# A change to a kernel

A Trainium2 kernel in raw Bass. Each change is traced through the code before it is run; then its result is given, and at the end why.

## The inputs

From the reference program:

~~~python
D_MODEL = 1024
BATCH = 1
SEQ = 512
DEPTH = 1
DEC_BATCH = 8
DEC_SEQ = 1
PAST_LEN = 4096
PAGE_SIZE = 128
W_CONF = D_MODEL // 2
CONF_K = 31
POOL_WINDOWS = (2, 4, 8, 16)
N_POOL_GROUPS = 4
W_POOL = D_MODEL // 2
POOL_GW = W_POOL // N_POOL_GROUPS
POOL_OUT_GW = D_MODEL // N_POOL_GROUPS
POOL_BUF = 15
W_SC = D_MODEL // 2
SC_K = 3
N_BRANCH = 3
SPLIT_SIZES = (W_CONF, W_CONF, W_POOL, W_SC, W_SC, W_SC, D_MODEL, D_MODEL, D_MODEL)
D_IN = 2 * W_CONF + W_POOL + 3 * W_SC + N_BRANCH * D_MODEL
N_GROUPS = 4
EXP_PER_GROUP = 4
N_EXPERTS = N_GROUPS * EXP_PER_GROUP
TOP_K_INNER = 2
D_FF_EXPERT = D_MODEL // 2
EPS = 1e-6
kernel_name = "hybrid_conv_pool_shortconv_hmoe_step"
~~~

The reference program's inputs, by name, type and shape:

~~~text
x_prompt: float32 [1, 512, 1024]
x_sample: float32 [8, 1, 1024]
state_conf: float32 [1, 8, 30, 512]
state_pool: float32 [1, 8, 15, 512]
state_sconv: float32 [1, 8, 2, 512]
c_prompt: float32 [1, 1024]
c_sample: float32 [8, 1024]
w_ada: float32 [1, 1024, 6144]
b_ada: float32 [1, 6144]
norm1_g: float32 [1, 1024]
norm2_g: float32 [1, 1024]
final_g: float32 [1024]
w_in: float32 [1, 1024, 6144]
conf_dw: float32 [1, 31, 512]
conf_dw_b: float32 [1, 512]
conf_ln_g: float32 [1, 512]
conf_ln_b: float32 [1, 512]
conf_pw: float32 [1, 512, 1024]
pool_w: float32 [1, 4, 128, 256]
pool_scale: float32 [1, 1024]
sc_dw: float32 [1, 3, 512]
sc_out: float32 [1, 512, 1024]
w_o: float32 [1, 1024, 1024]
router_g: float32 [1, 1024, 4]
router_g_b: float32 [1, 4]
router_e: float32 [1, 1024, 16]
router_e_b: float32 [1, 16]
exp_w1: float32 [1, 16, 1024, 512]
exp_w3: float32 [1, 16, 1024, 512]
exp_w2: float32 [1, 16, 512, 1024]
~~~

## The kernel

This version passes the check below. Parts that the changes do not touch are left out, as marked.

~~~python
from contextlib import ExitStack
import numpy as np
import concourse.bass as bass
from concourse import mybir
ALU = mybir.AluOpType
ACT = mybir.ActivationFunctionType
AX = mybir.AxisListType
F32 = mybir.dt.float32
F32R = mybir.dt.float32r
BF16 = mybir.dt.bfloat16
I32 = mybir.dt.int32
P = 128
D = 1024
KD = D // P
NP = 512
ND = 8
NT = NP + ND
HT = NT // 2
NTILE = NP // P + 1
W = D // 2
KW = W // P
# ... lines 22 to 24 left out
PB = 15
# ... lines 26 to 28 left out
NE = NG * EG
# ... lines 30 to 32 left out
COLS = 512
G_ADA = 6 * D // COLS
G_IN = DIN // COLS
RAW = 6
# ... lines 37 to 54 stand in the diff
N_WO = N_MIX + 9
N_EXP = N_WO + 8
MAX_TILES = NE + 2 * NT // P
# ... lines 58 to 64 stand in the diff
MERGE_ORDER = (4, 5, 6, 7, 0, 1, 2, 3)
R_TAPS, R_STAPS, R_CB, R_LG, R_LB, R_N1, R_PS = 0, 31, 34, 35, 36, 37, 39
R_BIAS = 41
N_PARAM = 45
def trunk_step(nc, x_prompt, x_sample, state_conf, state_pool, state_sconv, c_prompt, c_sample, w_ada,
# ... lines 70 to 76 left out
    with ctx:
        def sb(name, shape, dt=F32):
            return ctx.enter_context(nc.sbuf_tensor(name, shape, dt))
        def sem(name):
            return ctx.enter_context(nc.semaphore(name))
# ... lines 82 to 84 left out
        hT_hi = sb("hT_hi", [P, KD, NT], F32R)
# ... lines 86 to 88 left out
        pT = sb("pT", [P, KW, N_PARAM])
# ... lines 90 to 94 left out
        scaleT = sb("scaleT", [P, KD, ND + 1])
        shiftT = sb("shiftT", [P, KD, ND + 1])
        ident = sb("ident", [P, P])
        ones_w = sb("ones_w", [P, P])
        before = sb("before", [P, P], BF16)
# ... lines 100 to 104 left out
        c_pad = small[:, 0:16 * KD].rearrange("p (k s) -> p k s", k=KD)
# ... lines 106 to 117 left out
        ps = ctx.enter_context(nc.psum_tensor("ps", [P, 8, 512], F32))
# ... lines 119 to 128 left out
        def raw_place(n, turn=None):
            if n < N_APART:
                count, step = 1, TURN // RAW
                place, ready = nat_place[n], apart_ready[n]
            elif n < N_EXP:
                m = n - N_APART
                count, step = m // RAW + 1, TURN // RAW
                place = raw[:, m % RAW, :]
                ready = raw_ready[m % RAW]
            else:
                c, base = n - N_EXP, N_EXP - N_APART
                if c % TURN < RAW:
                    s = (base + c % TURN) % RAW
                    place, ready = raw[:, s, :], raw_ready[s]
                    count = (base - s + RAW - 1) // RAW + c // TURN + 1
                else:
                    place, ready = more_raw[c % TURN - RAW], more_ready[c % TURN - RAW]
                    count = c // TURN + 1
# ... lines 147 to 152 left out
        x_in = carve(region_a, 0, NTILE, D)
# ... lines 154 to 158 left out
        params = carve(region_a, 9216, W)[0:N_PARAM]
        zeros = carve(region_a, 7168, D)
        dec_in = carve(region_a, 8192, KD, ND)
        xsT = carve(region_a, 8256, KD, ND)
        mod_rest = region_a[0:ND + 1, 8320:8320 + 3 * D]
        gates = carve(region_a, 0, 3 * KD, NT)
# ... lines 165 to 169 left out
        more_raw = [region_a[:, at:at + QUARTER] for at in range(7168, 12288, QUARTER)]
        mod = region_b[0:C_LO + 16, 0:2 * D]
        xnT = carve(region_b, 4280, KD, NP)
# ... lines 173 to 179 stand in the diff
        ub = carve(region_b, 4280, KW, UB)
        pooled = carve(region_b, 6420, KW, NT)
        uc = carve(region_b, 8500, KW, UC)
        sbr = carve(region_b, 10588, KW, NT)
        squares = carve(region_b, 0, KW, NT)
        rstdT = carve(region_b, 4280, NT)
# ... lines 186 to 209 left out
        tmp_a = sb("tmp_a", [P, UB])
        tmp_b = sb("tmp_b", [P, UB])
        sig = pooled[:, 2:4, :]
        rcount = sb("rcount", [P, 16])
        begun = carve(tmp_a, 0, CHOICES, LISTED + 1)
        in_tile = carve(tmp_a, 260, CHOICES * LISTED // 2).bitcast(BF16).rearrange("p (c m) -> p c m", m=LISTED)
        tile_parts = carve(tmp_b, 0, CHOICES * LISTED).bitcast(BF16).rearrange("p (c a m) -> p c a m", a=2, m=LISTED)
        tile_start = carve(tmp_b, 260, LISTED + 1)
        from_last = late_raw[5][:, 0:NTILE * P]
        ld_c = sem("ld_c")
        ld_x = sem("ld_x")
# ... lines 221 to 227 stand in the diff
        fold_ready = sem("fold_ready")
        act_warm = sem("act_warm")
        ld_states = sem("ld_states")
# ... lines 231 to 241 left out
        raw_ready = [sem(f"raw_ready{s}") for s in range(RAW)]
        more_ready = [sem(f"more_ready{s}") for s in range(TURN - RAW)]
        hi_done = sem("hi_done")
        lo_done = sem("lo_done")
# ... lines 246 to 249 left out
        hT_hi_done = sem("hT_hi_done")
        hT_lo_done = sem("hT_lo_done")
# ... lines 252 to 258 left out
        mod_ready = sem("mod_ready")
        modT_done = sem("modT_done")
        scaleT_ready = sem("scaleT_ready")
        ssq_ready = sem("ssq_ready")
# ... lines 263 to 265 left out
        xT_done = sem("xT_done")
        xT_out = sem("xT_out")
        hT_sum = sem("hT_sum")
# ... lines 269 to 272 left out
        conv_ready = sem("conv_ready")
# ... lines 274 to 282 left out
        va_lo_done = sem("va_lo_done")
        mix_done = sem("mix_done")
        tail_ready = sem("tail_ready")
# ... lines 286 to 291 stand in the diff
        h2T_done = sem("h2T_done")
        h2T_ready = sem("h2T_ready")
        logit_done = sem("logit_done")
# ... lines 295 to 401 left out
        def _(sp):
            ada_v = w_ada[0].rearrange("(k p) n -> p k n", p=P)
# ... lines 404 to 407 left out
            def load(n, k, src):
                place, ready, _ = raw_place(n)
                sp.dma_start(place.rearrange("p (k n) -> p k n", k=k), src).then_inc(ready, 16)
            def quarter(n):
# ... lines 412 to 444 stand in the diff
                    sp.dma_start(mod_dram, mod_rest).then_inc(mod_stored, 16)
            def free(n):
                if n - RAW == N_MIX:
                    sp.wait_ge(mix_done, 11)
                else:
                    sp.wait_ge(hi_done, splits(n - RAW))
                    sp.wait_ge(lo_done, splits(n - RAW))
            free(N_MIX)
# ... lines 453 to 465 left out
            def turn_free(c, j):
                if j is not None:
                    sp.wait_ge(hi_done, TURN * j + (splits(N_EXP + c) - TURN))
                    sp.wait_ge(lo_done, TURN * j + (splits(N_EXP + c) - TURN))
# ... lines 470 to 498 left out
            def gap_load(h):
                g, q = G_ADA - 1 - h // 4, 2 * (h % 4)
                sp.dma_start(gap_place[h].rearrange("p (k n) -> p k n", k=2), ada_v[:, q:q + 2, g * COLS:(g + 1) * COLS]).then_inc(nat_ready[h], 16)
# ... lines 502 to 517 left out
            sp.wait_ge(gap_used, 4 * G_GAP)
# ... lines 519 to 533 left out
        def _(pe):
# ... lines 535 to 549 left out
            def ada_quarter(n, bank):
                q = n % 4
                pe.wait_ge(lo_done, n + 1)
                hi, lo = split_weights(n, 2)
                for k in range(2):
                    kk = 2 * q + k
                    pe.matmul(ps[0:C_LO + 16, bank, :], cT[:, kk, :], hi[:, k, :], start=(kk == 0), stop=False)
                    m = pe.matmul(ps[0:C_LO + 16, bank, :], cT[:, kk, :], lo[:, k, :], start=False, stop=(kk == KD - 1))
                m.then_inc(quarter_used, 1)
            def turn_x(k, bank):
                for i in range(NP // P):
                    t = pe.transpose(ps[:, bank, i * P:(i + 1) * P], x_in[:, i, k * P:(k + 1) * P], ident[:, :])
                t.then_inc(xT_done, 1)
            def turn_params():
# ... lines 564 to 574 stand in the diff
                if part < 2:
                    for c in range(2):
                        for h in range(2):
                            o = 240 * c + 120 * h
                            pe.transpose(ps[:, 5, o:o + 120], conf_raw[0:120, h, (2 * part + c) * P:(2 * part + c + 1) * P], ident[0:120, 0:120])
                        t = pe.transpose(ps[:, 5, 480 + 16 * c:496 + 16 * c], sconv_raw[0:16, (2 * part + c) * P:(2 * part + c + 1) * P], ident[0:16, 0:16])
                else:
                    for c in range(KW):
# ... lines 583 to 636 stand in the diff
                hi, lo = split_weights(n, 2)
# ... lines 638 to 644 stand in the diff
                for k in range(2):
                    kk = 2 * q + k
                    if g == 0 and m == 0:
                        pe.wait_ge(hT_lo_done, kk + 2 + kk // 4)
                    first, final = kk == 0, kk == KD - 1
                    for w, x, start, stop in ((hi, hT_hi, first, False), (hi, hT_lo, False, False), (lo, hT_hi, False, final)):
                        for h in range(2):
                            mm = pe.matmul(ps[:, 2 * m + h, 0:HT], w[:, k, ms], x[:, kk, h * HT:(h + 1) * HT], start=start, stop=stop)
                if m == 3:
# ... lines 654 to 674 stand in the diff
                    if g - G_HEAD < 3:
                        turn_states(g - G_HEAD)
                for q in range(4):
                    if kind == "a":
                        ada_quarter(4 * i + q, 4)
                    else:
                        for m in range(4):
                            z_part(g, q, m)
            unit = [0]
            def next_set():
                s = unit[0] % 4
                pe.wait_ge(set_free[s], 1 + G_IN + unit[0] // 4)
                unit[0] += 1
                return s
            def product(s, lhs, rhs, n):
                for k in range(n):
                    for h in range(2):
                        mm = pe.matmul(ps[:, 2 * s + h, 0:HT], lhs(k), rhs(k)[:, h * HT:(h + 1) * HT], start=(k == 0), stop=(k == n - 1))
                return mm.then_inc(mix_done, 1)
            def raw_weights(n, k):
# ... lines 695 to 702 stand in the diff
                t = pe.transpose(ps[0:23, 2 * s + 1, c * P:(c + 1) * P], ub[:, c, UB - 23:UB], ident[:, :])
            t.then_inc(mix_done, 1)
            s = next_set()
            pe.wait_ge(branch_c, KW)
            for c in range(KW):
                t = pe.transpose(ps[0:10, 2 * s, c * P:(c + 1) * P], uc[:, c, UC - 10:UC], ident[:, :])
# ... lines 709 to 716 left out
            for t in range(2 * KD):
# ... lines 718 to 720 left out
                if t % 2 == 0:
                    pe.wait_ge(lo_done, splits(n))
                s = next_set()
                w_h, w_l = split_weights(n, KW)
                for k in range(KW):
                    kk = k + (KW if t < KD else 0)
# ... lines 727 to 732 left out
            def w_o_part(out, i, q, k, w):
                n = rows(i)
                hi, lo = w
                kk = MERGE_ORDER[2 * q + k]
                x = (hT_hi[:, kk, i * P:i * P + n], hT_lo[:, kk, i * P:i * P + n])
                return three(out, x, (hi[:, k, :], lo[:, k, :]), q == 0 and k == 0, q == 3 and k == 1)
            for q in range(4):
                pe.wait_ge(lo_done, splits(N_WO + q))
# ... lines 741 to 748 left out
            def w_o_tile(i):
                if i >= 2:
                    pe.wait_ge(t_ready, i - 1)
                for q in range(4):
                    pe.wait_ge(lo_done, splits(N_WO + 4 + q))
# ... lines 754 to 773 left out
            pe.wait_ge(ld_router, 64)
            gap_at = [0]
            def gap_products(count):
# ... lines 777 to 783 stand in the diff
                        mm.then_inc(gap_used, 1)
                gap_at[0] += count
            for i in range(NTILE + 2):
# ... lines 787 to 828 left out
            def up(c, j, bank, x=(xgT_hi, xgT_lo), quarters=range(4)):
                for q in quarters:
                    n = N_EXP + c + q
                    pe.wait_ge(lo_done, TURN * j + splits(n))
                    hi, lo = split_weights(n, 2)
                    for k in range(2):
                        kk = 2 * q + k
                        mm = three(ps[:, bank, :], (x[0][:, kk, :], x[1][:, kk, :]), (hi[:, k, :], lo[:, k, :]), kk == 0, kk == KD - 1)
                    mm.then_inc(quarter_used, 1)
            def down(c, j):
                for q in range(KF):
                    n = N_EXP + c + q
                    pe.wait_ge(lo_done, TURN * j + splits(n))
# ... lines 842 to 927 left out
        def _(act):
            steps = [0]
            def link(ins):
                steps[0] += 1
                ins.then_inc(act_step, 1)
                act.wait_ge(act_step, steps[0])
            def hi(n, turn=None):
                place, ready, count = raw_place(n, turn)
                act.wait_ge(ready, count)
                if splits(n) > SPLIT or turn is not None:
                    act.wait_ge(quarter_used, splits(n) - SPLIT if turn is None else turn * TURN + (splits(n) - SPLIT))
                act.activation(w_hi[:, split_slot(n), :], place, ACT.Copy).then_inc(hi_done, 1)
            act.wait_ge(ld_c, 32)
            act.activation(c_raw[0:ND + 1, :], c_raw[0:ND + 1, :], ACT.Silu).then_inc(silu_c_ready, 1)
            for dst, src in row_loads:
                act.dma_start(dst, src).then_inc(ld_rows, 16)
            act.wait_ge(turned_out, 1)
# ... lines 945 to 955 stand in the diff
                    act.wait_ge(ssq_ready, n)
                act.activation(square_junk[0:rows(i), :], x_in[0:rows(i), i, :], ACT.Square, accum_out=sums[0:rows(i), 0, i:i + 1]).then_inc(ssq_ready, 1)
# ... lines 958 to 964 stand in the diff
                act.wait_ge(hT_raw, half + 1)
# ... lines 966 to 992 stand in the diff
            act.dma_start(rbias[:, 0:NG], router_g_b[0].partition_broadcast(P)).then_inc(ld_router, 16)
            act.dma_start(rbias[:, NG:NR], router_e_b[0].partition_broadcast(P)).then_inc(ld_router, 16)
            act.dma_start(conf_s[0, :, 0:CK - 2, :], state_conf[0, :, 1:CK - 1, :]).then_inc(out_stored, 16)
# ... lines 996 to 1002 stand in the diff
                elif kind == "z" and g == 10:
                    act.wait_ge(mod_stored, 16)
                for m in range(4):
# ... lines 1006 to 1008 left out
                    if g == 0:
                        act.activation(split(ua[:, m, CK - 1:UA]), halves(m), ACT.Copy).then_inc(set_free[m], 1)
# ... lines 1011 to 1014 left out
                    elif g == 2:
                        act.activation(split(ub[:, m, PB:UB]), halves(m), ACT.Copy).then_inc(set_free[m], 1)
                    elif g == 3:
                        act.activation(split(uc[:, m, SK - 1:UC]), halves(m), ACT.Copy).then_inc(set_free[m], 1)
                    elif g == 4:
                        act.activation(split(sbr[:, m, :]), halves(m), ACT.Copy).then_inc(set_free[m], 1)
# ... lines 1021 to 1024 left out
            act.wait_ge(quarter_used, splits(N_MIX - 1))
            for c in range(KW):
                act.wait_ge(branch_c, c + 1)
                act.activation(hT_hi[:, KW + c, :], sbr[:, c, :], ACT.Copy).then_inc(sbr_hi_done, 1)
            hi(N_MIX + 1)
            act.wait_ge(mix_done, 3)
            act.activation(tail[0:38, 0, :], ps[0:38, 2, :], ACT.Copy).then_inc(tail_ready, 1)
            act.activation(tail[0:23, 1, :], ps[0:23, 3, :], ACT.Copy).then_inc(set_free[1], 1)
            act.activation(tail[0:10, 2, :], ps[0:10, 4, :], ACT.Copy).then_inc(set_free[2], 1)
# ... lines 1034 to 1047 left out
            act.activation(tmp_b[:, 0:NT], tmp_a[:, 0:NT], ACT.Sqrt).then_inc(root_ready, 1)
            for c in range(KW + 1):
                if c < KW:
                    act.wait_ge(normed, c + 1)
                    act.activation(va[:, c, :], va[:, c, :], ACT.Silu, bias=pT[:, c, R_LB:R_LB + 1], scale=pT[:, c, R_LG:R_LG + 1]).then_inc(branch_a, 1)
                if c:
                    act.wait_ge(branch_a, c)
                    act.activation(hT_hi[:, c - 1, :], va[:, c - 1, :], ACT.Copy).then_inc(va_hi_done, 1)
            for q in range(5, 9):
                hi(N_MIX + q)
            for p, j in enumerate(MERGE_ORDER):
# ... lines 1059 to 1061 left out
                act.activation(hT_hi[:, j, :], gates[:, KD + j, :], ACT.Copy).then_inc(m_hi_done, 1)
# ... lines 1063 to 1082 left out
            def squares_of(i):
                n = rows(i)
                act.wait_ge(x1_ready, i + 1)
                act.activation(sq_row[0:n, :], x1[0:n, i, :], ACT.Square, accum_out=sums[0:n, 0, i:i + 1]).then_inc(ssq_ready, 1)
# ... lines 1087 to 1119 left out
            act.activation(g2_rows[:, COLS:D], ps[0:ND + 1, 6, :], ACT.Copy).then_inc(g2_out, 1)
# ... lines 1121 to 1124 left out
            def turned_rows_out(j):
                act.wait_ge(xgT_done, j + 1)
                act.activation(xgT_hi, ps[:, 2:4, :].rearrange("p b (k t) -> p (b k) t", k=4), ACT.Copy).then_inc(xgT_hi_done, 1)
            def y_out(jm, used):
                act.wait_ge(quarter_used, used)
                act.wait_ge(y_stored, jm * 16 + 1)
                act.activation(split(y_t), ps[:, 4:6, :], ACT.Copy).then_inc(y_out_done, 1)
# ... lines 1132 to 1134 left out
            def turned_product_out(j):
                act.wait_ge(actT_done, j + 1)
                act.activation(actT_hi, ps[:, 6, :].rearrange("p (k t) -> p k t", k=KF), ACT.Copy).then_inc(actT_hi_done, 1)
# ... lines 1138 to 1141 left out
            act.activation(first_hi[:, 0:4, :], ps[:, 2, :].rearrange("p (k t) -> p k t", k=4), ACT.Copy).then_inc(first_half_hi, 1)
            act.wait_ge(xgT_done, 1)
            act.activation(first_hi[:, 4:8, :], ps[:, 3, :].rearrange("p (k t) -> p k t", k=4), ACT.Copy).then_inc(xgT_hi_done, 1)
            act.wait_ge(gap_used, 4 * G_GAP)
            act.activation(g2_rows[:, 0:COLS], ps[0:ND + 1, 4, :], ACT.Copy).then_inc(g2_out, 1)
# ... lines 1147 to 1175 left out
            act.wait_ge(lo_done, TURN * last + splits(N_EXP + 5))
            act.activation(from_last[:, 0:NP], ps[:, 0, :], ACT.Copy).then_inc(from_last_ready, 1)
            act.activation(from_last[:, NP:], ps[:, 2, 0:P], ACT.Copy).then_inc(from_last_ready, 1)
            def scale_first(i):
                n = rows(i)
                act.wait_ge(yg_ready[END_EARLY.index(i)][0], 16)
                act.activation(yg[i][0][0:n, :], yg[i][0][0:n, :], ACT.Copy, scale=share_part[0:n, 0, i:i + 1]).then_inc(yg_scaled, 1)
            act.wait_ge(lo_done, TURN * last + splits(N_EXP + 4))
            act.wait_ge(slots_ready, 1)
            scale_first(0)
            for i in range(1, 4):
                for k in range(2):
                    act.activation(diag[:, 2 * (i - 1) + k, :], ident[:, :], ACT.Copy, scale=share_part[:, k, i:i + 1]).then_inc(diag_ready, 1)
# ... lines 1189 to 1191 left out
            for h in range(2):
                act.activation(y_t[:, h * COLS:(h + 1) * COLS], ps[:, 4 + h, :], ACT.Copy).then_inc(y_out_done, 1)
            act.activation(sums[:, 2, 0:1], sums[:, 1, 0:1], ACT.Sqrt)
            for p, t in enumerate(END_ORDER):
                n = rows(t)
                act.wait_ge(x2_ready, p + 1)
                act.activation(sq_row[0:n, :], x1[0:n, t, :], ACT.Square, accum_out=sums[0:n, 0, NTILE + t:NTILE + t + 1]).then_inc(ssq_ready, 1)
# ... lines 1199 to 1202 left out
        def _(pool):
            pool.memset(ident[:, :], 0.0).then_inc(pool_chain, 1)
            pool.memset(before[:, :], 1.0).then_inc(pool_chain, 1)
            pool.memset(ones_w[:, :], 1.0 / W).then_inc(pool_chain, 1)
# ... lines 1207 to 1215 left out
            def branch_rest(first, branch, hi_ready, signal):
                for c in range(KW):
                    pool.wait_ge(hi_ready, c + 1)
                    pool.tensor_tensor(hT_lo[:, first + c, :], branch[:, c, :], hT_hi[:, first + c, :].bitcast(F32), ALU.subtract).then_inc(signal, 1)
# ... lines 1220 to 1256 left out
            for i in (0, 4, 1, 2, 3):
                n = rows(i)
                if i == 4:
                    pool.wait_ge(lo_done, TURN * last + splits(N_EXP + 3))
# ... lines 1261 to 1265 left out
        def _(dve):
            steps = [0]
            def link(ins, signal=None, value=0):
                if signal is None:
                    steps[0] += 1
                ins.then_inc(dve_step if signal is None else signal, 1)
                dve.wait_ge(dve_step if signal is None else signal, steps[0] if signal is None else value)
# ... lines 1273 to 1290 left out
            def lo(n, turn=None):
                count = splits(n) if turn is None else turn * TURN + splits(n)
                dve.wait_ge(hi_done, count)
                rest(w_lo[:, split_slot(n), :], raw_place(n)[0], w_hi[:, split_slot(n), :]).then_inc(lo_done, 1)
            dve.memset(cT[:, :, 16:C_LO].bitcast(F32), 0.0)
            link(dve.memset(small[:, :], 0.0))
            dve.wait_ge(turned, 1)
            link(dve.tensor_copy(c_pad[:, :, 0:ND + 1], ps[:, 0, 0:9 * KD].rearrange("p (k s) -> p k s", s=9)), turned_out, 1)
            dve.wait_ge(cT_split, 1)
            rest(cT[:, :, C_LO:C_LO + 16], c_pad, cT[:, :, 0:16]).then_inc(cT_split, 1)
            dve.tensor_tensor(fold[:, :], ident[0:C_LO + 16, 0:ND + 1], ident[0:C_LO + 16, C_LO:C_LO + ND + 1], ALU.add).then_inc(fold_ready, 1)
            def mod_group(g):
# ... lines 1303 to 1324 stand in the diff
                    dve.tensor_copy(confT[:, 2 * part:2 * part + 2, :, :].rearrange("p c s r -> p (c s r)"), ps[:, 5, 0:480])
                    dve.tensor_copy(sconvT[:, 2 * part:2 * part + 2, :, :].rearrange("p c s r -> p (c s r)"), ps[:, 5, 480:512])
                else:
                    dve.tensor_copy(poolT[:, :, :, :], ps[:, 5, 0:480].rearrange("p (c s r) -> p c s r", c=KW, s=ND))
            def mean_squares():
                dve.wait_ge(ssq_ready, NTILE)
                dve.tensor_scalar(sums[:, 1, 0:NTILE], sums[:, 0, 0:NTILE], 1.0 / D, EPS, ALU.mult, ALU.add).then_inc(ms_ready, 1)
# ... lines 1332 to 1342 stand in the diff
                ks = slice(4 * half, 4 * half + 4)
                link(dve.tensor_tensor(dec_in[:, ks, :], xsT[:, ks, :], scaleT[:, ks, 0:ND], ALU.mult))
                dve.tensor_tensor(dec_in[:, ks, :], dec_in[:, ks, :], shiftT[:, ks, 0:ND], ALU.add).then_inc(hT_raw, 1)
            def sampled_rest(half):
                ks = slice(4 * half, 4 * half + 4)
                dve.wait_ge(hT_hi_done, 5 * half + 1)
# ... lines 1349 to 1400 stand in the diff
            dve.wait_ge(ld_mod, 16)
            def glu():
                for m in range(4):
                    dve.wait_ge(set_free[m], 1 + 2)
                    dve.tensor_tensor(ua[:, m, CK - 1:UA], ua[:, m, CK - 1:UA], sig[:, m % 2, :], ALU.mult).then_inc(z_dve, 1)
            def taps(t):
                for c in range(KW):
                    w = pT[:, c, R_TAPS + t:R_TAPS + t + 1]
                    if t:
                        dve.wait_ge(conv_step, KW * (t - 1) + c + 1)
                        dve.scalar_tensor_tensor(va[:, c, 0:NP], ua[:, c, t:t + NP], w, va[:, c, 0:NP], ALU.mult, ALU.add).then_inc(conv_step, 1)
                    else:
                        dve.wait_ge(z_dve, c + 1)
                        dve.tensor_scalar(va[:, c, 0:NP], ua[:, c, 0:NP], w, pT[:, c, R_CB:R_CB + 1], ALU.mult, ALU.add).then_inc(conv_step, 1)
            def conv_sampled():
# ... lines 1416 to 1424 left out
                dve.tensor_tensor(va_d, va_d, pT[:, :, R_CB:R_CB + 1].broadcast_to([P, KW, ND]), ALU.add).then_inc(conv_ready, 1)
            def pooling(g):
                w = WINDOWS[g]
                dve.wait_ge(set_free[g], 1 + 3)
                src, n = ub[:, g, 0:PB + NP], 1
                for dst in (tmp_a, tmp_b, tmp_a, tmp_b)[:g + 1]:
                    at = 2 * n - 1
                    link(dve.tensor_tensor(dst[:, at:PB + NP], src[:, at:PB + NP], src[:, at - n:PB + NP - n], ALU.add))
                    src, n = dst, 2 * n
# ... lines 1434 to 1459 left out
            for n in range(N_HEAD + 6, N_MIX):
# ... lines 1461 to 1467 left out
                if n % 4 == 0 and ITEMS[n // 4 - 1][0] == "a":
                    if ITEMS[n // 4 - 1][1] - G_HEAD < 3:
                        states_out(ITEMS[n // 4 - 1][1] - G_HEAD)
                    mod_group(ITEMS[n // 4 - 1][1])
                if 11 <= q < 11 + CK:
                    taps(q - 11)
                elif q == 11 + CK:
                    conv_sampled()
                elif 11 + CK < q <= 11 + CK + len(WINDOWS):
# ... lines 1477 to 1484 stand in the diff
            def unit(n):
                dve.wait_ge(*unit_done(n))
                return n % 4
            def free_at(n):
                return 1 + G_IN + n // 4 + 1
            for j in range(KD):
                s = unit(3 + j)
                dve.scalar_tensor_tensor(split(gates[:, KD + j, :]), halves(s), pT[:, j % 4, R_PS + j // 4:R_PS + j // 4 + 1], split(gates[:, KD + j, :]), ALU.mult, ALU.mult).then_inc(set_free[s], 1)
# ... lines 1493 to 1495 left out
            dve.tensor_copy(tmp_a[:, 0:NT], tmp_b[:, 0:NT]).then_inc(ms_ready, 1)
# ... lines 1497 to 1500 left out
            def merged_rest(p):
                dve.wait_ge(m_hi_done, p + 1)
                j = MERGE_ORDER[p]
                rest(hT_lo[:, j, :], gates[:, KD + j, :], hT_hi[:, j, :]).then_inc(m_lo_done, 1)
# ... lines 1505 to 1510 left out
            for c in range(KW):
                if c in (0, 3):
                    merge(c // 3)
                dve.tensor_tensor(va[:, c, :], va[:, c, :], rstdT, ALU.mult).then_inc(normed, 1)
# ... lines 1515 to 1542 left out
            def row_means(i, col, n_ssq, n_root):
                n = rows(i)
                dve.wait_ge(ssq_ready, n_ssq)
# ... lines 1546 to 1622 left out
            dve.tensor_tensor(gdiff, glog, group_max.broadcast_to(T5), ALU.subtract).then_inc(diff_ready, 1)
# ... lines 1624 to 1627 left out
            dve.tensor_tensor(first_row, first_slot[:, :, None].broadcast_to([P, NTILE, P]),
                              first_no[:, None, :].broadcast_to([P, NTILE, P]), ALU.is_equal).then_inc(first_marked, 1)
            for one, oh in ((one_a, onehot[:, 0]), (one_b, onehot[:, 1])):
                dve.tensor_tensor(oh.rearrange("p t (g j) -> p t g j", g=NG), gone[:, :, :, None].broadcast_to([P, NTILE, NG, EG]),
                                  one[:, :, None, :].broadcast_to([P, NTILE, NG, EG]), ALU.mult).then_inc(onehots_ready, 1)
# ... lines 1633 to 1635 left out
            count, tiles = ps[:, 7, NTILE * NE:(NTILE + 1) * NE], tiles16[:, 8:]
# ... lines 1637 to 1639 left out
            src = tiles16
            for s, dst in ((1, scan_a), (2, scan_b), (4, scan_a), (8, scan_b)):
                link(dve.tensor_tensor(dst[:, 8:], src[:, 8:], src[:, 8 - s:8 - s + NE], ALU.add))
                src = dst
# ... lines 1644 to 1671 left out
            for k in range(2):
                cs = slice(k * NTILE, (k + 1) * NTILE)
# ... lines 1674 to 1743 left out
            for p in range(NTILE + 2):
                if p < NTILE:
                    i, bank = END_ORDER[p], END_BANK[p]
# ... lines 1747 to 1779 left out
~~~

## The check

Each version is built for the chip and then run in the instruction-level simulator with its race detector on. The run must end, and the outputs must be finite and agree with the reference within bounds. A version can fail by a data race, a semaphore race, a deadlock, NaN or inf, wrong values, a read of memory that it has not written, or a refusal by the build. The simulator fills memory that was never written with NaN and refuses most reads of bytes that still belong to an earlier tile.

## Change 1, to the kernel above

~~~diff
--- before.py
+++ after.py
@@ -37,18 +37,19 @@
 SPLIT = 4
 QUARTER = 1024
 TURN = 12
-G_SPLIT = 2
+G_WHOLE = 2
 G_HEAD = 4
 G_GAP = 2
-ITEMS = [("a", g) for g in range(G_SPLIT)] + [("z", 0), ("z", 1)]
+HEAD_GROUPS = [g for g in range(G_HEAD) if g != G_WHOLE]
+ITEMS = [("a", g) for g in HEAD_GROUPS] + [("z", 0), ("z", 1)]
 for _g in range(G_ADA - G_GAP - G_HEAD):
     ITEMS += [("a", G_HEAD + _g), ("z", 2 + _g)]
 ITEMS += [("z", _g) for _g in range(2 + G_ADA - G_GAP - G_HEAD, G_IN)]
 A_AT = {g: i for i, (kind, g) in enumerate(ITEMS) if kind == "a"}
 SPLIT_GROUPS = [g for kind, g in ITEMS if kind == "a"]
-N_NAT = 4 * (G_HEAD - G_SPLIT)
+N_NAT = 4
 Z_AT = [ITEMS.index(("z", g)) for g in range(G_IN)]
-N_HEAD = 4 * G_SPLIT
+N_HEAD = 4 * len(HEAD_GROUPS)
 N_MIX = 4 * len(ITEMS)
 N_APART = 2
 C_LO = 32
@@ -58,7 +59,7 @@
 LISTED = MAX_TILES + 1
 CHOICES = 2 * NTILE
 NR = NG + NE
-X_BANK = (2, 3, 4, 1, 2, 3, 4, 1)
+X_BANK = (2, 3, 6, 0, 2, 3, 6, 0)
 END_EARLY = (0, 4)
 END_ORDER = (0, 1, 4, 2, 3)
 END_BANK = (6, 2, 0, 4, 6)
@@ -173,7 +174,7 @@
         nat_place = [region_b[:, at:at + QUARTER] for at in (2048, 3072, 8376, 9400, 10424, 11448, 12472)]
         nat_place.append(region_a[:, 9728:9728 + QUARTER])
         def native_place(h):
-            return nat_place[(h + N_APART) % len(nat_place)]
+            return nat_place[h + N_APART]
         UA, UB, UC = CK - 1 + NT, PB + NT, SK - 1 + NT
         ua = carve(region_b, 0, KW, UA)
         va = carve(region_b, 2200, KW, NT)
@@ -221,7 +222,7 @@
         x_rooted = sem("x_rooted")
         shift_done = sem("shift_done")
         x_landed = [sem(f"x_landed{i}") for i in range(NTILE)]
-        nat_ready = [sem(f"nat_ready{h}") for h in range(N_NAT)]
+        nat_ready = [sem(f"nat_ready{h}") for h in range(4 * G_GAP)]
         apart_ready = [sem(f"apart_ready{n}") for n in range(N_APART)]
         nat_used = sem("nat_used")
         nat_out = sem("nat_out")
@@ -286,6 +287,8 @@
         merged = sem("merged")
         wo_done = sem("wo_done")
         t_ready = sem("t_ready")
+        pair_summed = sem("pair_summed")
+        va_summed = sem("va_summed")
         x1_ready = sem("x1_ready")
         h2_ready = sem("h2_ready")
         h2_stored = [sem(f"h2_stored{i}") for i in range(3)]
@@ -412,33 +415,24 @@
                 kind, g = ITEMS[n // 4]
                 k = 2 * (n % 4)
                 load(n, 2, (ada_v if kind == "a" else in_v)[:, k:k + 2, g * COLS:(g + 1) * COLS])
-            def native(h):
-                g, k = G_SPLIT + h // 4, 2 * (h % 4)
-                if h + N_APART >= len(nat_place):
-                    sp.wait_ge(hi_done, h + N_APART - len(nat_place) + 1)
-                    sp.wait_ge(lo_done, h + N_APART - len(nat_place) + 1)
-                sp.dma_start(native_place(h).rearrange("p (k n) -> p k n", k=2), ada_v[:, k:k + 2, g * COLS:(g + 1) * COLS]).then_inc(nat_ready[h], 16)
-            for n in range(N_HEAD):
+            for n in range(4):
                 quarter(n)
+            for h in range(N_NAT):
+                sp.dma_start(native_place(h).rearrange("p (k n) -> p k n", k=2), ada_v[:, 2 * h:2 * h + 2, G_WHOLE * COLS:(G_WHOLE + 1) * COLS]).then_inc(nat_ready[h], 16)
             sp.dma_start(x_in[0:ND, 4, :], x_sample.rearrange("b t d -> (b t) d")).then_inc(x_landed[4], 16)
             for i in range(NP // P):
                 sp.dma_start(x_in[:, i, :], x_prompt[0, i * P:(i + 1) * P, :]).then_inc(x_landed[i], 16)
-            for h in range(4):
-                native(h)
-            for n in range(N_HEAD, N_MIX):
-                if n == N_HEAD + 2:
-                    for h in range(4, N_NAT):
-                        native(h)
-                elif n == N_HEAD + RAW:
+            for n in range(4, N_MIX):
+                if n == N_HEAD + RAW - 2:
                     for dst, src in state_loads:
                         sp.dma_start(dst, src).then_inc(ld_states, 16)
-                elif n == N_HEAD + RAW + 2:
-                    sp.wait_ge(hT_lo_done, KD + 2)
+                elif n == N_HEAD + RAW:
+                    sp.wait_ge(ssq_ready, NTILE)
                     sp.wait_ge(turned, 2)
-                    sp.wait_ge(nat_used, N_NAT)
                     sp.dma_start(mod_rest, b_ada[0, 2 * D:5 * D].partition_broadcast(ND + 1)).then_inc(ld_mod, 16)
-                sp.wait_ge(hi_done, n - RAW + 1)
-                sp.wait_ge(lo_done, n - RAW + 1)
+                if n >= N_APART + RAW:
+                    sp.wait_ge(hi_done, n - RAW + 1)
+                    sp.wait_ge(lo_done, n - RAW + 1)
                 quarter(n)
                 if n == 4 * A_AT[G_ADA - G_GAP - 1] + 4 + RAW:
                     sp.wait_ge(mod_ready, len(SPLIT_GROUPS))
@@ -564,11 +558,11 @@
                 pe.wait_ge(ld_rows, 16 * len(row_loads))
                 for c in range(KW):
                     cs = slice(c * P, (c + 1) * P)
-                    t = pe.transpose(ps[:, 1, c * N_PARAM:(c + 1) * N_PARAM], params[:, cs], ident[0:N_PARAM, 0:N_PARAM])
+                    t = pe.transpose(ps[:, 0, c * N_PARAM:(c + 1) * N_PARAM], params[:, cs], ident[0:N_PARAM, 0:N_PARAM])
                 t.then_inc(turned, 1)
             def turn_sampled():
                 for k in range(KD):
-                    t = pe.transpose(ps[:, 0, 256 + 8 * k:264 + 8 * k], x_in[0:ND, 4, k * P:(k + 1) * P], ident[0:ND, 0:ND])
+                    t = pe.transpose(ps[:, 5, 8 * k:8 * k + 8], x_in[0:ND, 4, k * P:(k + 1) * P], ident[0:ND, 0:ND])
                 t.then_inc(xT_done, 1)
             def turn_states(part):
                 pe.wait_ge(ld_states, 16 * len(state_loads))
@@ -583,54 +577,65 @@
                         t = pe.transpose(ps[:, 5, 120 * c:120 * c + 120], pool_raw[0:120, c * P:(c + 1) * P], ident[0:120, 0:120])
                 t.then_inc(turned, 1)
             def native_quarter(h):
-                g, q = h // 4, h % 4
                 pe.wait_ge(nat_ready[h], 16)
                 w = native_place(h).rearrange("p (k n) -> p k n", k=2)
                 for k in range(2):
-                    kk = 2 * q + k
-                    m = pe.matmul(ps[0:16, 5 + g, :], c_pad[:, kk, :], w[:, k, :], start=(kk == 0), stop=(kk == KD - 1))
+                    kk = 2 * h + k
+                    m = pe.matmul(ps[0:16, 5, :], c_pad[:, kk, :], w[:, k, :], start=(kk == 0), stop=(kk == KD - 1))
                 m.then_inc(nat_used, 1)
             def head_running(count):
                 for _ in range(count):
-                    pe.transpose(ps[:, 6, 0:P], ident[:, :], ident[:, :])
+                    pe.transpose(ps[:, 7, 0:P], ident[:, :], ident[:, :])
             def turn_mod(g, bank, at):
-                if g >= G_SPLIT:
-                    pe.wait_ge(nat_out, g - G_SPLIT + 1)
+                if g == G_WHOLE:
+                    pe.wait_ge(nat_out, 1)
                 else:
-                    pe.wait_ge(mod_ready, g + 1)
+                    pe.wait_ge(mod_ready, HEAD_GROUPS.index(g) + 1)
                 for k in range(4):
                     o = at + 9 * k
                     part = mod[:, (4 * g + k) * P:(4 * g + k + 1) * P]
-                    if g >= G_SPLIT:
+                    if g == G_WHOLE:
                         t = pe.transpose(ps[:, bank, o:o + 9], part[0:ND + 1, :], ident[0:ND + 1, 0:ND + 1])
                     else:
                         t = pe.matmul(ps[:, bank, o:o + 9], part, fold[:, :], start=True, stop=True)
                 return t
+            head_running(32)
             pe.wait_ge(cT_split, 2)
             for n in range(4):
                 ada_quarter(n, 4)
-            for n in range(4, 8):
+            turn_params()
+            for h in range(N_NAT):
+                native_quarter(h)
+            pe.wait_ge(fold_ready, 1)
+            turn_mod(0, 1, 0)
+            head_running(8)
+            turn_mod(2, 1, 36).then_inc(modT_done, 1)
+            head_running(24)
+            for n in range(4, 6):
                 ada_quarter(n, 7)
-            turn_params()
-            pe.wait_ge(fold_ready, 1)
-            turn_mod(0, 0, 0)
-            turn_mod(1, 0, 36).then_inc(modT_done, 1)
-            head_running(16)
-            native_quarter(0)
-            native_quarter(1)
             pe.wait_ge(xn_ready, NTILE)
-            for p, b in ((0, 2), (1, 3), (2, 4)):
-                turn_x(p, b)
-            native_quarter(2)
-            native_quarter(3)
-            for k in range(3, KD):
-                if k >= 4:
-                    pe.wait_ge(xT_out, k - 3)
+            for k in range(2):
                 turn_x(k, X_BANK[k])
             turn_sampled()
-            native_quarter(4)
-            turn_mod(2, 7, 0).then_inc(modT_done, 1)
-            native_quarter(5)
+            ada_quarter(6, 7)
+            for k in range(2, 4):
+                turn_x(k, X_BANK[k])
+            ada_quarter(7, 7)
+            for k in range(4, 6):
+                pe.wait_ge(hT_sum, k - 3)
+                pe.wait_ge(hT_hi_done, k - 2)
+                turn_x(k, X_BANK[k])
+                ada_quarter(k + 4, 4)
+            for k in range(6, KD):
+                pe.wait_ge(hT_sum, k - 3)
+                pe.wait_ge(hT_hi_done, k - 2)
+                turn_x(k, X_BANK[k])
+            ada_quarter(10, 4)
+            turn_mod(1, 7, 0)
+            ada_quarter(11, 4)
+            head_running(6)
+            turn_mod(3, 7, 36).then_inc(modT_done, 1)
+            head_running(6)
             def z_part(g, q, m):
                 n = 4 * Z_AT[g] + q
                 pe.wait_ge(lo_done, n + 1)
@@ -638,7 +643,7 @@
                 ms = slice(m * P, (m + 1) * P)
                 if q == 0:
                     pe.wait_ge(set_free[m], g + 1)
-                    if m == 2 and g and ITEMS[n // 4 - 1][0] == "a":
+                    if m == 2 and ITEMS[n // 4 - 1][0] == "a":
                         pe.wait_ge(mod_ready, SPLIT_GROUPS.index(ITEMS[n // 4 - 1][1]) + 1)
                     elif m == 3 and g == 0:
                         pe.wait_ge(scaleT_ready, 2)
@@ -654,21 +659,11 @@
                     mm.then_inc(quarter_used, 1)
                 elif q == 3:
                     mm.then_inc(z_done, 1)
-            pe.wait_ge(xT_out, KD)
-            for m in range(3):
-                z_part(0, 0, m)
-            native_quarter(6)
-            native_quarter(7)
-            z_part(0, 1, 0)
-            turn_mod(3, 6, 0).then_inc(modT_done, 1)
-            z_part(0, 1, 1)
-            z_part(0, 1, 2)
-            for q in range(2):
-                z_part(0, q, 3)
-            for q in range(2, 4):
+            pe.wait_ge(xT_out, KD // 2)
+            for q in range(4):
                 for m in range(4):
                     z_part(0, q, m)
-            for i in range(G_SPLIT + 1, len(ITEMS)):
+            for i in range(len(HEAD_GROUPS) + 1, len(ITEMS)):
                 kind, g = ITEMS[i]
                 if kind == "a":
                     pe.wait_ge(set_free[2], 1 + sum(at < i for at in Z_AT))
@@ -695,8 +690,8 @@
                 place, ready, count = raw_place(n)
                 pe.wait_ge(ready, count)
                 return place.rearrange("p (k n) -> p k n", k=k)
-            pe.wait_ge(conv_ready, 1)
-            product(next_set(), lambda k: ones_w[:, :], lambda k: va[:, k, :], KW)
+            pe.wait_ge(va_summed, 1)
+            product(next_set(), lambda k: ones_w[:, :], lambda k: tmp_b[:, 0:NT], 1)
             s = next_set()
             for c in range(KW):
                 pe.transpose(ps[0:38, 2 * s, c * P:(c + 1) * P], ua[:, c, UA - 38:UA], ident[:, :])
@@ -777,7 +772,7 @@
                 for n in range(gap_at[0], gap_at[0] + count):
                     h, kk = n // 2, n % 8
                     if n % 2 == 0:
-                        pe.wait_ge(nat_ready[h], 32)
+                        pe.wait_ge(nat_ready[h], 32 if h < N_NAT else 16)
                     w = gap_place[h].rearrange("p (k n) -> p k n", k=2)
                     mm = pe.matmul(ps[0:16, (6, 4)[n // 8], :], c_pad[:, kk, :], w[:, n % 2, :], start=(kk == 0), stop=(kk == KD - 1))
                     if n % 2:
@@ -945,11 +940,10 @@
             act.activation(cT[:, :, 0:16], c_pad, ACT.Copy).then_inc(cT_split, 1)
             act.wait_ge(sums_ready, 1)
             act.activation(sums[:, 2, NTILE:NTILE + 1], sums[:, 1, NTILE:NTILE + 1], ACT.Sqrt).then_inc(act_warm, 1)
-            def native_out(g):
-                act.wait_ge(nat_used, 4 * g + 4)
-                act.activation(mod[0:ND + 1, (G_SPLIT + g) * COLS:(G_SPLIT + g + 1) * COLS], ps[0:ND + 1, 5 + g, :], ACT.Copy).then_inc(nat_out, 1)
-            for n in range(N_HEAD):
+            for n in range(4):
                 hi(n)
+            act.wait_ge(nat_used, N_NAT)
+            act.activation(mod[0:ND + 1, G_WHOLE * COLS:(G_WHOLE + 1) * COLS], ps[0:ND + 1, 5, :], ACT.Copy).then_inc(nat_out, 1)
             for n, i in enumerate((4, 0, 1, 2, 3)):
                 act.wait_ge(x_landed[i], 16)
                 if n:
@@ -958,7 +952,7 @@
             act.wait_ge(ms_ready, 1)
             act.activation(sums[:, 2, 0:NTILE], sums[:, 1, 0:NTILE], ACT.Sqrt).then_inc(root_ready, 1)
             def turned_x(k):
-                act.wait_ge(xT_done, k + 1)
+                act.wait_ge(xT_done, k + 2)
                 act.activation(xnT[:, k, :], ps[:, X_BANK[k], :], ACT.Copy).then_inc(xT_out, 1)
             def input_sampled(half):
                 act.wait_ge(scaleT_ready, half + 1)
@@ -966,27 +960,33 @@
                 ks = slice(4 * half, 4 * half + 4)
                 act.activation(hT_hi[:, ks, NP:NT], dec_in[:, ks, :], ACT.Copy).then_inc(hT_hi_done, 1)
             def input_prompt(k):
-                act.activation(hT_hi[:, k, 0:NP], xnT[:, k, :], ACT.Identity, bias=shiftT[:, k, ND:ND + 1], scale=scaleT[:, k, ND:ND + 1]).then_inc(hT_hi_done, 1)
+                if k < 4:
+                    act.wait_ge(xT_done, k + 1 + (k >= 2))
+                src = ps[:, X_BANK[k], :] if k < 4 else xnT[:, k, :]
+                act.activation(hT_hi[:, k, 0:NP], src, ACT.Identity, bias=shiftT[:, k, ND:ND + 1], scale=scaleT[:, k, ND:ND + 1]).then_inc(hT_hi_done, 1)
             for i in (2, 3):
                 act.wait_ge(x_rooted, 1)
                 act.activation(x_in[:, i, :], x_in[:, i, :], ACT.Copy, scale=sums[:, 3, i:i + 1]).then_inc(xn_ready, 1)
-            for k in range(3):
+            hi(4)
+            hi(5)
+            input_sampled(0)
+            input_prompt(0)
+            input_prompt(1)
+            hi(6)
+            input_prompt(2)
+            hi(7)
+            input_prompt(3)
+            hi(8)
+            turned_x(4)
+            hi(9)
+            for k in range(5, KD):
                 turned_x(k)
-            hi(8)
-            hi(9)
-            native_out(0)
-            for k in range(3, KD):
-                turned_x(k)
-            input_sampled(0)
-            for k in range(4):
-                input_prompt(k)
-            hi(10)
-            hi(11)
-            native_out(1)
+            for n in range(10, 14):
+                hi(n)
             input_sampled(1)
             for k in range(4, KD):
                 input_prompt(k)
-            for n in range(N_HEAD + 4, N_HEAD + 7):
+            for n in range(N_HEAD + 2, N_HEAD + 7):
                 hi(n)
             act.dma_start(wrouter[:, :, 0:NG], router_g[0].rearrange("(k p) n -> p k n", p=P)).then_inc(ld_router, 16)
             act.dma_start(wrouter[:, :, NG:NR], router_e[0].rearrange("(k p) n -> p k n", p=P)).then_inc(ld_router, 16)
@@ -996,7 +996,7 @@
             act.dma_start(pool_s[0, :, 0:PB - 1, :], state_pool[0, :, 1:PB, :]).then_inc(out_stored, 16)
             act.dma_start(sconv_s[0, :, 0:SK - 2, :], state_sconv[0, :, 1:SK - 1, :]).then_inc(out_stored, 16)
             act.wait_ge(pads_ready, 1)
-            for i in range(G_SPLIT, len(ITEMS)):
+            for i in range(len(HEAD_GROUPS), len(ITEMS)):
                 kind, g = ITEMS[i]
                 if kind == "z" and g == 9:
                     act.wait_ge(y_zeroed, 16 * (MAX_TILES - NE))
@@ -1303,22 +1303,21 @@
                 cols = mod[:, g * COLS:(g + 1) * COLS] if g < G_HEAD else mod_rest[:, (g - G_HEAD) * COLS:(g - G_HEAD + 1) * COLS]
                 dve.wait_ge(quarter_used, 4 * A_AT[g] + 4)
                 if g < G_HEAD:
-                    dve.tensor_copy(cols, ps[0:C_LO + 16, (4, 7)[g], :]).then_inc(mod_ready, 1)
+                    dve.tensor_copy(cols, ps[0:C_LO + 16, 7 if g == 1 else 4, :]).then_inc(mod_ready, 1)
                     return
                 bank = 4
                 link(dve.tensor_tensor(cols, ps[0:ND + 1, bank, :], cols, ALU.add))
                 dve.tensor_tensor(cols, ps[C_LO:C_LO + ND + 1, bank, :], cols, ALU.add).then_inc(mod_ready, 1)
             def params_out():
                 dve.wait_ge(turned, 2)
-                link(dve.tensor_copy(pT[:, :, :], ps[:, 1, 0:KW * N_PARAM].rearrange("p (c r) -> p c r", c=KW)))
-            def shift_out():
-                dve.wait_ge(modT_done, 1)
-                for h in range(2):
-                    dve.tensor_tensor(shiftT[:, 4 * h:4 * h + 4, :], ps[:, 0, 36 * h:36 * h + 36].rearrange("p (k s) -> p k s", s=9),
-                                      pT[:, :, R_BIAS + h:R_BIAS + h + 1].broadcast_to([P, KW, ND + 1]), ALU.add).then_inc(shift_done, 1)
+                link(dve.tensor_copy(pT[:, :, :], ps[:, 0, 0:KW * N_PARAM].rearrange("p (c r) -> p c r", c=KW)))
+            def shift_out(half):
+                dve.wait_ge(modT_done, half + 1)
+                dve.tensor_tensor(shiftT[:, 4 * half:4 * half + 4, :], ps[:, (1, 7)[half], 0:36].rearrange("p (k s) -> p k s", s=9),
+                                  pT[:, :, R_BIAS + half:R_BIAS + half + 1].broadcast_to([P, KW, ND + 1]), ALU.add).then_inc(shift_done, 1)
             def sampled_out():
-                dve.wait_ge(xT_done, KD + 1)
-                link(dve.tensor_copy(xsT, ps[:, 0, 256:320].rearrange("p (k s) -> p k s", k=KD)))
+                dve.wait_ge(xT_done, 3)
+                link(dve.tensor_copy(xsT, ps[:, 5, 0:64].rearrange("p (k s) -> p k s", k=KD)))
             def states_out(part):
                 dve.wait_ge(turned, 3 + part)
                 if part < 2:
@@ -1332,11 +1331,11 @@
             def norm_root():
                 rsqrt(sums[:, 1, 0:NTILE], sums[:, 2, 0:NTILE], sums[:, 3, 0:NTILE], sums[:, 2, 0:NTILE], 1)
             def scale_out(half):
-                dve.wait_ge(modT_done, half + 2)
+                dve.wait_ge(modT_done, half + 1)
                 ks = slice(4 * half, 4 * half + 4)
                 def row(r):
                     return pT[:, :, r + half:r + half + 1].broadcast_to([P, KW, ND + 1])
-                turned_scale = ps[:, 7, 0:36] if half == 0 else ps[:, 6, 0:36]
+                turned_scale = ps[:, (1, 7)[half], 36:72]
                 link(dve.tensor_tensor(scaleT[:, ks, :], turned_scale.rearrange("p (k s) -> p k s", s=9), row(R_BIAS + 2), ALU.add))
                 link(dve.scalar_tensor_tensor(scaleT[:, ks, :], scaleT[:, ks, :], 1.0, row(R_N1), ALU.add, ALU.mult), scaleT_ready, half + 1)
             def sampled_input(half):
@@ -1349,52 +1348,65 @@
                 dve.wait_ge(hT_raw, half + 1)
                 rest(hT_lo[:, ks, NP:NT], dec_in[:, ks, :], hT_hi[:, ks, NP:NT]).then_inc(hT_lo_done, 1)
             def prompt_sum(k):
-                dve.wait_ge(xT_out, k + 1)
+                if k < 4:
+                    dve.wait_ge(xT_done, k + 1 + (k >= 2))
+                else:
+                    dve.wait_ge(xT_out, k - 3)
                 if k >= 2:
                     dve.wait_ge(hT_lo_done, k + (k - 2) // 4)
-                dve.tensor_scalar((tmp_a, tmp_b)[k % 2][:, 0:NP], xnT[:, k, :], scaleT[:, k, ND:ND + 1], shiftT[:, k, ND:ND + 1], ALU.mult, ALU.add).then_inc(hT_sum, 1)
+                src = ps[:, X_BANK[k], :] if k < 4 else xnT[:, k, :]
+                dve.tensor_scalar((tmp_a, tmp_b)[k % 2][:, 0:NP], src, scaleT[:, k, ND:ND + 1], shiftT[:, k, ND:ND + 1], ALU.mult, ALU.add).then_inc(hT_sum, 1)
             def prompt_rest(k):
                 dve.wait_ge(hT_sum, k + 1)
                 dve.wait_ge(hT_hi_done, k + 2 + k // 4)
                 rest(hT_lo[:, k, 0:NP], (tmp_a, tmp_b)[k % 2][:, 0:NP], hT_hi[:, k, 0:NP]).then_inc(hT_lo_done, 1)
             for n in range(4):
                 lo(n)
-            lo(4)
             mod_group(0)
-            for n in range(5, N_HEAD):
-                lo(n)
-            mod_group(1)
             params_out()
-            shift_out()
+            shift_out(0)
+            scale_out(0)
             mean_squares()
             norm_root()
-            dve.wait_ge(shift_done, 2)
+            dve.wait_ge(shift_done, 1)
             dve.sem_inc(x_rooted, 1)
             for t in (4, 0, 1):
                 dve.tensor_scalar(x_in[0:rows(t), t, :], x_in[0:rows(t), t, :], sums[0:rows(t), 3, t:t + 1], None, ALU.mult).then_inc(xn_ready, 1)
-            lo(8)
-            lo(9)
+            lo(4)
+            lo(5)
+            prompt_sum(0)
             sampled_out()
-            scale_out(0)
             sampled_input(0)
-            prompt_sum(0)
+            prompt_sum(1)
             sampled_rest(0)
             prompt_rest(0)
-            for k in range(1, 4):
-                prompt_sum(k)
-                prompt_rest(k)
+            lo(6)
+            prompt_rest(1)
+            prompt_sum(2)
+            lo(7)
+            mod_group(1)
+            prompt_sum(3)
+            prompt_rest(2)
+            lo(8)
+            prompt_rest(3)
+            lo(9)
             lo(10)
+            lo(11)
+            lo(12)
+            mod_group(3)
+            shift_out(1)
             scale_out(1)
+            dve.wait_ge(shift_done, 2)
             sampled_input(1)
             prompt_sum(4)
             sampled_rest(1)
             prompt_rest(4)
-            lo(11)
+            lo(13)
             for k in range(5, KD):
                 prompt_sum(k)
                 prompt_rest(k)
-            lo(N_HEAD + 4)
-            lo(N_HEAD + 5)
+            for n in range(N_HEAD + 2, N_HEAD + 6):
+                lo(n)
             dve.memset(ua[:, :, 0:CK - 1], 0.0)
             dve.memset(ub[:, :, 0:PB], 0.0)
             dve.memset(uc[:, :, 0:SK - 1], 0.0).then_inc(pads_ready, 1)
@@ -1477,8 +1489,12 @@
                     pooling(q - 12 - CK)
                 if q >= 44:
                     short_conv(q - 44)
+            dve.wait_ge(conv_ready, 1)
+            dve.tensor_tensor(tmp_b[:, 0:NT], va[:, 0, :], va[:, 1, :], ALU.add).then_inc(pair_summed, 1)
+            dve.tensor_tensor(tmp_a[:, 0:NT], va[:, 2, :], va[:, 3, :], ALU.add).then_inc(pair_summed, 1)
+            dve.wait_ge(pair_summed, 2)
+            dve.tensor_tensor(tmp_b[:, 0:NT], tmp_b[:, 0:NT], tmp_a[:, 0:NT], ALU.add).then_inc(va_summed, 1)
             dve.wait_ge(mix_done, 1)
-            dve.wait_ge(conv_ready, 1)
             for c in range(KW):
                 s = dve.tensor_tensor(split(va[:, c, :]), split(va[:, c, :]), halves(0), ALU.subtract)
                 s.then_inc(centred if c < KW - 1 else set_free[0], 1)
~~~

### Trace

1. The hunks, in order.
- Constants: G_SPLIT becomes G_WHOLE; HEAD_GROUPS is [0,1,3]; ITEMS starts a0,a1,a3,z0,z1; N_NAT=4, N_HEAD=12, N_MIX=84 (was 80). X_BANK is (2,3,6,0,2,3,6,0).
- native_place drops its modulo; nat_ready has 8 entries; pair_summed and va_summed are new.
- SP: natives are loaded after quarters 0-3; the state and mod_rest loads move, with other waits.
- PE: params go to bank 0, sampled rows to bank 5, natives to bank 5, head_running to bank 7, turned mod to banks 1 and 7; head order is new.
- PE later: the mean product reads tmp_b once; the gap wait is 32 or 16.
- ACT: native output is inline; input_prompt reads PSUM for k<4; order is new.
- DVE: shift_out and scale_out go by half; prompt_sum reads PSUM for k<4; va is summed before the product.

2. Renumbering. A_AT is {0:0, 1:1, 3:2, 4:5, ...}, and SPLIT_GROUPS has 9 members. DVE's later loop starts at N_HEAD+6=18 and ends at 83: 66 trips, as 14..79 was. At n=24, ITEMS[5] is a4, so mod_group(4) is reached. The definition of q is left out.

3. SP slots. Quarters 0 and 1 use nat_place[0] and [1]; quarters 2-7 use raw slots 0-5. The first reuse is n=8 (slot 0, last held by n=2). `if n >= N_APART + RAW:` waits for hi_done and lo_done at 3, exactly n=2 split. Natives 0-3 take nat_place[2..5], columns 8376-12472 of region_b; xnT ends at 4280+4096=8376. No overlap.

4. mod_rest (region_a 8320-11392) drops the waits on hT_lo_done and nat_used. dec_in and xsT end at 8320. params at 9216 is read by turn_params, covered by `sp.wait_ge(turned, 2)`. nat_place[7] at 9728 holds nothing before the gap now. square_junk's place is left out; `sp.wait_ge(ssq_ready, NTILE)` covers its squares.

5. Gap weights: nat_ready[0..3] got 16 in the head, so 32 there and 16 for h=4..7 match one gap load each.

6. Does the head deadlock? mod_group(0) needs quarter_used 4, given by ada_quarter(0..3). turn_mod(2) needs nat_out 1: ACT runs hi(0..3), then waits nat_used 4, which PE gives after turn_params (ld_rows is issued by ACT earlier). modT_done 1 frees shift_out(0) and scale_out(0). x_rooted follows, so xn_ready reaches 5. hi(4) needs quarter_used 1, long met.
- xT_done goes 1, 2, then 3 for sampled, then 4, 5 for k=2,3. input_prompt(2) waits k+1+1=4; turned_x(4) waits 6. Both match.
- turn_x(4) waits hT_sum 1 and hT_hi_done 2 (sampled half 0 plus k=0); turn_x(7) waits 4 and 5. Each is reached without needing the waiting transpose.
- mod_group(3) waits quarter_used 4*2+4=12, after ada_quarter(11); ACT's hi(10..13) needs at most quarter_used 10 and PE supplies it. The head therefore reaches modT_done 2.

7. Banks 0, 4 and 5. Bank 0 takes c (copied before turned_out), params (copied before xn_ready), then turn_x(3). Bank 5 takes natives (ACT's copy ends before nat_out, which PE awaited) and then sampled rows. Bank 4's second group starts at n=8, after mod_ready 1. Each closes by the wait named.

8. Banks 2, 3, 6, 0 for k<4: can ACT and DVE read one bank at once? input_prompt(0) reads `ps[:, X_BANK[k], :]` after xT_done; prompt_sum(0) reads the same bank after xT_done 1. For k=0 ACT's input_sampled(0) waits hT_raw, and DVE's prompt_sum(0) comes before sampled_input(0) in DVE order, though sampled_out's link does not wait for prompt_sum's own signal. For k=2, ACT waits only xT_done 4 and DVE xT_done 4 and hT_lo_done 2; nothing puts one read after the other. The Trainium skill's PSUM page says two engines on one bank and quadrant at once collide, reads against reads included. This is a possible fault whose visibility depends on timing.

9. Bank 7. Who writes it? head_running writes `ps[:, 7, 0:P]`, columns 0-127. The early calls (32, 8, 24) precede ada_quarter(4), which opens the group in that bank; nothing live is there. ada_quarter(4..7) has no head_running between its parts, and mod_group(1) copies the result before `turn_mod(1, 7, 0)`, which waits mod_ready 2.

10. The end of the head reads:
`turn_mod(1, 7, 0)`, `ada_quarter(11, 4)`, `head_running(6)`, `turn_mod(3, 7, 36).then_inc(modT_done, 1)`, `head_running(6)`.
turn_mod(1) puts the second shift half in bank 7 columns 0-35. The first head_running(6) then overwrites columns 0-127 with the identity, so that half is already lost; its only reader, shift_out(1), waits modT_done 2. turn_mod(3) writes columns 36-71 and signals. The last head_running(6) writes columns 0-127 again, with no wait before it.

11. Is any order left between that last batch and DVE? DVE's shift_out(1) does `dve.wait_ge(modT_done, half + 1)` and reads `ps[:, 7, 0:36]`; scale_out(1) reads `ps[:, 7, 36:72]`. The increment is on turn_mod(3)'s last matmul, and the six transposes come after it on PE's queue. PE's next waits are later still. So PE writes and DVE reads the same columns of bank 7 unordered, on every schedule. In the old code head_running used bank 6, and finished before any native product went there.

12. The rest. pads: the memsets on ua, ub, uc follow modT_done 2 and later hi_done counts, so mod and native reads are over. The va sum: `pair_summed` 2 orders both halves before the final add; the product waits va_summed, and one ones_w product of the sum equals the four accumulated ones. tmp_a and tmp_b are free once the pooling chain is linked; the short_conv body is left out.

13. Weighing. Certain on every schedule: the unordered PE writes against DVE reads in bank 7. The clobbered shift half would also give wrong values, but only at the final comparison. Step 8's shared reads fall under the same kind of fault. The forecast is a data race on PSUM bank 7, seen when shift_out(1) and scale_out(1) read it.

Verdict before the run: it fails with a data race (chance of passing: 3 in 100).

### Result

The version failed with a data race.

~~~text
PsumBankConflict: PSUM bank conflict (core 0): Activation READ(ps) and the earlier DVE READ(ps) both use PSUM bank 3, partitions 0-31, and nothing orders them: the earlier instruction is DVE instruction #58 and engine Activation is only synchronized with DVE instructions through #57.
Prior Instruction I-6330 : DVE TensorScalarPtr wait:S[xT_done]>=2 out=[dt.float32@tmp_b_set:[[535, 128], [1, 512]]] in=[dt.float32@ps_set+1536:[[4096, 128], [1, 512]], dt.float32@scaleT_set+17:[[72, 128], [1, 1]], dt.float32@shiftT_set+17:[[72, 128], [1, 1]]] op0=AluOpType.mult reverse0=False op1=AluOpType.add reverse1=False apply_transpose=False is_tensor_scalar_addr=False is_scalar_tensor_tensor=False is_tensor_tensor_scan=False negate_second_output=False  update:S[hT_sum]++1
Current Instruction I-5251 : ACT Activation wait:S[xT_done]>=2 out=[dt.float32r@hT_hi_set+520:[[4160, 128], [1, 512]]] in=[dt.float32@ps_set+1536:[[4096, 128], [1, 512]], dt.float32@shiftT_set+17:[[72, 128], [1, 1]], dt.float32@scaleT_set+17:[[72, 128], [1, 1]], 0] func=ActivationFunctionType.Identity  update:S[hT_hi_done]++1
~~~

## Trying a fix

Step 8 found it: in bank 3, DVE #58 is `prompt_sum(1)` and I-5251 is `input_prompt(1)`; both wait only for `xT_done` 2. ACT needs `hT_sum` k+1 before its read, for k = 1 to 3. Steps 10 and 11 name bank 7's fault, also mended.

~~~diff
--- before.py
+++ after.py
@@ -584,7 +584,7 @@
                     m = pe.matmul(ps[0:16, 5, :], c_pad[:, kk, :], w[:, k, :], start=(kk == 0), stop=(kk == KD - 1))
                 m.then_inc(nat_used, 1)
-            def head_running(count):
+            def head_running(count, bank=7):
                 for _ in range(count):
-                    pe.transpose(ps[:, 7, 0:P], ident[:, :], ident[:, :])
+                    pe.transpose(ps[:, bank, 0:P], ident[:, :], ident[:, :])
             def turn_mod(g, bank, at):
                 if g == G_WHOLE:
@@ -634,7 +634,7 @@
             turn_mod(1, 7, 0)
             ada_quarter(11, 4)
-            head_running(6)
+            head_running(6, 5)
             turn_mod(3, 7, 36).then_inc(modT_done, 1)
-            head_running(6)
+            head_running(6, 5)
             def z_part(g, q, m):
                 n = 4 * Z_AT[g] + q
@@ -963,4 +963,5 @@
                 if k < 4:
                     act.wait_ge(xT_done, k + 1 + (k >= 2))
+                    act.wait_ge(hT_sum, k + 1)
                 src = ps[:, X_BANK[k], :] if k < 4 else xnT[:, k, :]
                 act.activation(hT_hi[:, k, 0:NP], src, ACT.Identity, bias=shiftT[:, k, ND:ND + 1], scale=scaleT[:, k, ND:ND + 1]).then_inc(hT_hi_done, 1)
~~~

Of the `input_prompt` calls, each early `prompt_sum(k)` needs only those below k, and `lo(7)` needs `hi(7)`, which stands before `input_prompt(3)`, so the new wait closes no cycle. Bank 5 is free for the last two batches: PE's `hT_hi_done` wait before `turn_x(4)` follows `sampled_out`, and bank 7 keeps both turned halves. The remaining risk is a hidden fault in left-out lines, such as the uses of `tmp_a`, `tmp_b` or the gap places. Chance of passing: 80 in 100.

The patched version passed the check.

The pass confirms that the patched version meets the check, though it was not run on a chip. The `hT_sum` wait cures the shared reads; at k = 0 it adds nothing, since the `hT_raw` wait already covers that pair. For k = 1 to 3 it gives up the overlap of ACT's read with DVE's. The move to bank 5 was not tested alone; the code calls for it.

## Why change 1 failed

The Trainium skill's PSUM page decides it: two engines on one bank and quadrant at once collide, reads against reads included. If the reads overlap, a chip raises `PSUM_COLLISION` and mostly returns wrong data (not run). Before the change ACT alone read the transposed prompt in PSUM, in `turned_x`, and DVE read the SBUF copy `xnT` after `xT_out`.

The trace in hindsight. The forecast outcome, a data race, was right, but steps 11 and 13 staked it on bank 7, while the message names bank 3. Step 8 held the real mechanism but tested k=0 and k=2, not k=1.

Step 8, "visibility depends on timing", is false for this check, which objects to the missing order. Step 13, "seen when shift_out(1) and scale_out(1) read it", is false: the run stopped at ACT's read in `input_prompt(1)`, which conflicts with the read of `prompt_sum(1)`, earlier in DVE's order than those two.

The bank 7 overwrite in steps 10 and 11 stands in the code, but no run reached it. The patched version lacks it, through `head_running(6, 5)`. Step 8's doubt about k=0 is settled by the code: `input_sampled(0)` waits for `hT_raw`, which follows `prompt_sum(0)`.

Left-out lines underlie step 4 (`square_junk`), step 5 (`gap_place`), step 6 (`splits`) and step 12 (`short_conv`).

To carry over. When a change makes ACT and DVE read a PSUM result directly instead of an SBUF copy, check for every k a wait that orders the two reads with each other; a shared wait on the producer orders neither.
